# SBUF placement of the PEER-phase buffers over the retired mixer buffers, and the start of the expert-weight preparation on the Vector engine

A Trainium2 kernel in raw Bass, reviewed for correctness before it was run.

## The reference

~~~python
import math
import jax, jax.numpy as jnp
from jax import lax
import numpy as np
D_MODEL = 1024
BATCH = 1
SEQ = 256
DEPTH = 1
NSA_HEADS = 8
NSA_KV_GROUPS = 2
NSA_REP = NSA_HEADS // NSA_KV_GROUPS
NSA_DH = 64
CMP_LEN = 32
CMP_STRIDE = 16
CMP_HIDDEN = 256
SLC_BLOCK = 64
SLC_TOP_N = 16
WINDOW = 512
NSA_Q_CHUNK = 64
MLA_HEADS = 8
MLA_Q_RANK = 256
MLA_KV_RANK = 128
MLA_NOPE = 64
MLA_ROPE = 32
MLA_V = 64
MLA_Q_BLOCK = 128
ROPE_THETA = 10000.0
T5_BUCKETS = 32
T5_MAX_DIST = 128
PEER_HEADS = 8
PEER_N_KEYS = 128
PEER_N_EXPERTS = PEER_N_KEYS * PEER_N_KEYS
PEER_KEY_DIM = 128
PEER_TOPK = 16
PEER_TOKEN_CHUNK = 128
NORM_EPS = 1e-6
MASK_VALUE = -1e30
FORCE_BONUS = 1e4
NSA_Q_COLS = NSA_HEADS * NSA_DH
NSA_KV_COLS = 6 * NSA_KV_GROUPS * NSA_DH
NSA_GATE_COLS = 3 * NSA_HEADS
MERGE_GATE_COLS = 2 * D_MODEL
IN_SPLITS = (NSA_Q_COLS, NSA_KV_COLS, NSA_GATE_COLS, MLA_Q_RANK, MLA_KV_RANK, MLA_ROPE, MERGE_GATE_COLS)
IN_COLS = sum(IN_SPLITS)
kernel_name = "hybrid_nsa_mla_peer_layer"
def rmsnorm(x, g):
    xf = x.astype(jnp.float32)
    y = xf * lax.rsqrt(jnp.mean(xf * xf, axis=-1, keepdims=True) + NORM_EPS)
    return y.astype(x.dtype) * g
def masked_softmax(logits, mask, axis):
    logits = jnp.where(mask, logits.astype(jnp.float32), MASK_VALUE)
    m = jnp.max(logits, axis=axis, keepdims=True)
    e = jnp.exp(logits - m) * mask
    return e / jnp.maximum(jnp.sum(e, axis=axis, keepdims=True), 1e-30)
def t5_bucket(n):
    n = jnp.maximum(n, 0)
    max_exact = T5_BUCKETS // 2
    ratio = jnp.maximum(n, max_exact).astype(jnp.float32) / max_exact
    large = max_exact + (jnp.log(ratio) / math.log(T5_MAX_DIST / max_exact)
                         * (T5_BUCKETS - max_exact)).astype(jnp.int32)
    large = jnp.minimum(large, T5_BUCKETS - 1)
    return jnp.where(n < max_exact, n, large)
def split_cols(a, sizes):
    offsets = np.cumsum(np.array(sizes))[:-1].tolist()
    return jnp.split(a, offsets, axis=-1)
def apply_rope(x, cos, sin):
    half = x.shape[-1] // 2
    x1, x2 = x[..., :half], x[..., half:]
    return jnp.concatenate([x1 * cos - x2 * sin, x2 * cos + x1 * sin], axis=-1)
def nsa_mixer(q, kv, gate_logits, t5_bias, cmp_pos_k, cmp_pos_v,
              cmp_k_w1, cmp_k_w2, cmp_v_w1, cmp_v_w2):
    B, S, _ = q.shape
    G, R, Dh = NSA_KV_GROUPS, NSA_REP, NSA_DH
    scale = Dh ** -0.5
    q = q.reshape(B, S, G, R, Dh)
    kv = kv.reshape(B, S, 6, G, Dh)
    k_cr, v_cr, k_slc, v_slc, k_win, v_win = [kv[:, :, i] for i in range(6)]
    t5_gr = t5_bias.reshape(T5_BUCKETS, G, R)
    pos = jnp.arange(S, dtype=jnp.int32)
    NC = (S - CMP_LEN) // CMP_STRIDE + 1
    cmp_start = jnp.arange(NC, dtype=jnp.int32) * CMP_STRIDE
    cmp_tok = cmp_start[:, None] + jnp.arange(CMP_LEN, dtype=jnp.int32)[None, :]
    def compress(src, pos_emb, w1, w2):
        blk = src[:, cmp_tok] + pos_emb[None, None, :, None, :]
        blk = blk.transpose(0, 1, 3, 2, 4).reshape(B, NC, G, CMP_LEN * Dh)
        return jax.nn.gelu(blk @ w1, approximate=False) @ w2
    k_c = compress(k_cr, cmp_pos_k, cmp_k_w1, cmp_k_w2)
    v_c = compress(v_cr, cmp_pos_v, cmp_v_w1, cmp_v_w2)
    cmp_end = cmp_start + CMP_LEN - 1
    dist_c = pos[:, None] - cmp_end[None, :]
    mask_c = dist_c >= 0
    bias_c = t5_gr[t5_bucket(dist_c)].transpose(2, 3, 0, 1)
    logit_c = jnp.einsum('bsgrd,bcgd->bgrsc', q, k_c).astype(jnp.float32) * scale + bias_c
    p_c = masked_softmax(logit_c, mask_c, -1)
    o_cmp = jnp.einsum('bgrsc,bcgd->bsgrd', p_c.astype(v_c.dtype), v_c)
    NB = S // SLC_BLOCK
    blk_start = jnp.arange(NB, dtype=jnp.int32) * SLC_BLOCK
    overlap = ((cmp_start[:, None] < blk_start[None, :] + SLC_BLOCK)
               & (cmp_start[:, None] + CMP_LEN > blk_start[None, :])).astype(jnp.float32)
    imp = jnp.einsum('bgrsc,cn->bgsn', p_c, overlap)
    cur = pos // SLC_BLOCK
    j = jnp.arange(NB, dtype=jnp.int32)
    forced = (j[None, :] == 0) | (j[None, :] == cur[:, None]) | (j[None, :] == cur[:, None] - 1)
    future = blk_start[None, :] > pos[:, None]
    score = jnp.where(future, -1.0, jnp.where(forced, FORCE_BONUS, imp))
    top_n = min(SLC_TOP_N, NB)
    _, sel_idx = lax.top_k(score, top_n)
    k_sb = k_slc.reshape(B, NB, SLC_BLOCK, G, Dh).transpose(0, 3, 1, 2, 4)
    v_sb = v_slc.reshape(B, NB, SLC_BLOCK, G, Dh).transpose(0, 3, 1, 2, 4)
    k_wp = jnp.pad(k_win, ((0, 0), (WINDOW, 0), (0, 0), (0, 0)))
    v_wp = jnp.pad(v_win, ((0, 0), (WINDOW, 0), (0, 0), (0, 0)))
    C = NSA_Q_CHUNK
    NQ = S // C
    q_ch = q.reshape(B, NQ, C, G, R, Dh).transpose(1, 0, 2, 3, 4, 5)
    idx_ch = sel_idx.reshape(B, G, NQ, C, top_n).transpose(2, 0, 1, 3, 4)
    b_ix = jnp.arange(B)[:, None, None, None]
    g_ix = jnp.arange(G)[None, :, None, None]
    g_ix5 = jnp.arange(G)[None, :, None, None, None]
    def chunk_fn(args):
        c, qc, idx = args
        t = c * C + jnp.arange(C, dtype=jnp.int32)
        ks = k_sb[b_ix, g_ix, idx]
        vs = v_sb[b_ix, g_ix, idx]
        kpos = idx[..., None] * SLC_BLOCK + jnp.arange(SLC_BLOCK, dtype=jnp.int32)
        d_s = t[None, None, :, None, None] - kpos
        bias_s = jnp.moveaxis(t5_gr[t5_bucket(d_s), g_ix5], -1, 2)
        logit_s = jnp.einsum('bcgrd,bgcnkd->bgrcnk', qc, ks).astype(jnp.float32) * scale + bias_s
        p_s = masked_softmax(logit_s, (d_s >= 0)[:, :, None], (-2, -1))
        o_s = jnp.einsum('bgrcnk,bgcnkd->bcgrd', p_s.astype(vs.dtype), vs)
        kw = lax.dynamic_slice_in_dim(k_wp, c * C, WINDOW + C, axis=1)
        vw = lax.dynamic_slice_in_dim(v_wp, c * C, WINDOW + C, axis=1)
        wpos = c * C - WINDOW + jnp.arange(WINDOW + C, dtype=jnp.int32)
        d_w = t[:, None] - wpos[None, :]
        mask_w = (d_w >= 0) & (d_w < WINDOW) & (wpos[None, :] >= 0)
        bias_w = t5_gr[t5_bucket(d_w)].transpose(2, 3, 0, 1)
        logit_w = jnp.einsum('bcgrd,bkgd->bgrck', qc, kw).astype(jnp.float32) * scale + bias_w
        p_w = masked_softmax(logit_w, mask_w, -1)
        o_w = jnp.einsum('bgrck,bkgd->bcgrd', p_w.astype(vw.dtype), vw)
        return o_s, o_w
    o_slc, o_win = lax.map(chunk_fn, (jnp.arange(NQ, dtype=jnp.int32), q_ch, idx_ch))
    o_slc = o_slc.transpose(1, 0, 2, 3, 4, 5).reshape(B, S, G, R, Dh)
    o_win = o_win.transpose(1, 0, 2, 3, 4, 5).reshape(B, S, G, R, Dh)
    gate = jax.nn.sigmoid(gate_logits.astype(jnp.float32)).astype(q.dtype).reshape(B, S, G, R, 3)
    o = gate[..., 0:1] * o_cmp + gate[..., 1:2] * o_slc + gate[..., 2:3] * o_win
    return o.reshape(B, S, NSA_HEADS * Dh)
def mla_mixer(c_q_raw, c_kv_raw, k_rope_raw, q_norm_g, kv_norm_g, w_uq, w_ukv):
    B, S, _ = c_q_raw.shape
    H = MLA_HEADS
    q = (rmsnorm(c_q_raw, q_norm_g) @ w_uq).reshape(B, S, H, MLA_NOPE + MLA_ROPE)
    q_nope, q_rope = q[..., :MLA_NOPE], q[..., MLA_NOPE:]
    kv = (rmsnorm(c_kv_raw, kv_norm_g) @ w_ukv).reshape(B, S, H, MLA_NOPE + MLA_V)
    k_nope, v = kv[..., :MLA_NOPE], kv[..., MLA_NOPE:]
    inv_freq = ROPE_THETA ** (-jnp.arange(0, MLA_ROPE, 2, dtype=jnp.float32) / MLA_ROPE)
    ang = jnp.arange(S, dtype=jnp.float32)[:, None] * inv_freq[None, :]
    cos, sin = jnp.cos(ang).astype(q.dtype), jnp.sin(ang).astype(q.dtype)
    q_rope = apply_rope(q_rope, cos[None, :, None, :], sin[None, :, None, :])
    k_rope = apply_rope(k_rope_raw, cos[None], sin[None])
    scale = (MLA_NOPE + MLA_ROPE) ** -0.5
    QB = MLA_Q_BLOCK
    NQ = S // QB
    qn_b = q_nope.reshape(B, NQ, QB, H, MLA_NOPE).transpose(1, 0, 2, 3, 4)
    qr_b = q_rope.reshape(B, NQ, QB, H, MLA_ROPE).transpose(1, 0, 2, 3, 4)
    kpos = jnp.arange(S, dtype=jnp.int32)
    def block_fn(args):
        c, qn, qr = args
        t = c * QB + jnp.arange(QB, dtype=jnp.int32)
        logits = (jnp.einsum('bqhd,bkhd->bhqk', qn, k_nope)
                  + jnp.einsum('bqhd,bkd->bhqk', qr, k_rope)).astype(jnp.float32) * scale
        p = masked_softmax(logits, kpos[None, :] <= t[:, None], -1)
        return jnp.einsum('bhqk,bkhd->bqhd', p.astype(v.dtype), v)
    o = lax.map(block_fn, (jnp.arange(NQ, dtype=jnp.int32), qn_b, qr_b))
    return o.transpose(1, 0, 2, 3, 4).reshape(B, S, H * MLA_V)
def peer_ffn(xn, w_query, sub_keys, u, v):
    B, S, D = xn.shape
    T = B * S
    H, K = PEER_HEADS, PEER_TOPK
    xt = xn.reshape(T, D)
    q = (xt @ w_query).reshape(T, H, 2, PEER_KEY_DIM // 2)
    s = jnp.einsum('thpd,hpkd->thpk', q, sub_keys).astype(jnp.float32)
    s_top, i_top = lax.top_k(s, K)
    cand = s_top[:, :, 0, :, None] + s_top[:, :, 1, None, :]
    cand_idx = i_top[:, :, 0, :, None] * PEER_N_KEYS + i_top[:, :, 1, None, :]
    best, pick = lax.top_k(cand.reshape(T, H, K * K), K)
    expert = jnp.take_along_axis(cand_idx.reshape(T, H, K * K), pick, axis=-1)
    g = jax.nn.softmax(best, axis=-1)
    C = PEER_TOKEN_CHUNK
    NT = T // C
    def chunk_fn(args):
        xc, ec, gc = args
        ue = u[ec]
        ve = v[ec]
        a = jax.nn.gelu(jnp.einsum('chkd,cd->chk', ue, xc).astype(jnp.float32), approximate=False)
        return jnp.einsum('chk,chkd->cd', (gc * a).astype(ve.dtype), ve)
    y = lax.map(chunk_fn, (xt.reshape(NT, C, D), expert.reshape(NT, C, H, K), g.reshape(NT, C, H, K)))
    return y.reshape(B, S, D)
def setup_inputs(seed: int = 0) -> dict:
    key = jax.random.key(seed)
    ks = jax.random.split(key, 23)
    L = DEPTH
    def nrm(k, shape, scale):
        return jax.random.normal(k, shape, jnp.float32) * scale
    def gain(k, shape):
        return 1.0 + 0.01 * jax.random.normal(k, shape, jnp.float32)
    return {
        "x": nrm(ks[0], (BATCH, SEQ, D_MODEL), 1.0),
        "ln_mix_g": gain(ks[1], (L, D_MODEL)),
        "w_in": nrm(ks[2], (L, D_MODEL, IN_COLS), D_MODEL ** -0.5),
        "nsa_cmp_pos_k": nrm(ks[3], (L, CMP_LEN, NSA_DH), 0.1),
        "nsa_cmp_pos_v": nrm(ks[4], (L, CMP_LEN, NSA_DH), 0.1),
        "nsa_cmp_k_w1": nrm(ks[5], (L, CMP_LEN * NSA_DH, CMP_HIDDEN), (CMP_LEN * NSA_DH) ** -0.5),
        "nsa_cmp_k_w2": nrm(ks[6], (L, CMP_HIDDEN, NSA_DH), CMP_HIDDEN ** -0.5),
        "nsa_cmp_v_w1": nrm(ks[7], (L, CMP_LEN * NSA_DH, CMP_HIDDEN), (CMP_LEN * NSA_DH) ** -0.5),
        "nsa_cmp_v_w2": nrm(ks[8], (L, CMP_HIDDEN, NSA_DH), CMP_HIDDEN ** -0.5),
        "mla_q_norm_g": gain(ks[9], (L, MLA_Q_RANK)),
        "mla_kv_norm_g": gain(ks[10], (L, MLA_KV_RANK)),
        "mla_w_uq": nrm(ks[11], (L, MLA_Q_RANK, MLA_HEADS * (MLA_NOPE + MLA_ROPE)), MLA_Q_RANK ** -0.5),
        "mla_w_ukv": nrm(ks[12], (L, MLA_KV_RANK, MLA_HEADS * (MLA_NOPE + MLA_V)), MLA_KV_RANK ** -0.5),
        "w_branch_nsa": nrm(ks[13], (L, NSA_HEADS * NSA_DH, D_MODEL), (NSA_HEADS * NSA_DH) ** -0.5),
        "w_branch_mla": nrm(ks[14], (L, MLA_HEADS * MLA_V, D_MODEL), (MLA_HEADS * MLA_V) ** -0.5),
        "w_out": nrm(ks[15], (L, D_MODEL, D_MODEL), D_MODEL ** -0.5),
        "ln_ffn_g": gain(ks[16], (L, D_MODEL)),
        "peer_w_query": nrm(ks[17], (L, D_MODEL, PEER_HEADS * PEER_KEY_DIM), D_MODEL ** -0.5),
        "peer_sub_keys": nrm(ks[18], (L, PEER_HEADS, 2, PEER_N_KEYS, PEER_KEY_DIM // 2), (PEER_KEY_DIM // 2) ** -0.5),
        "peer_u": nrm(ks[19], (L, PEER_N_EXPERTS, D_MODEL), D_MODEL ** -0.5),
        "peer_v": nrm(ks[20], (L, PEER_N_EXPERTS, D_MODEL), 0.5),
        "t5_bias": nrm(ks[21], (T5_BUCKETS, NSA_HEADS), 0.2),
        "ln_final_g": gain(ks[22], (D_MODEL,)),
    }
def reference(x, ln_mix_g, w_in, nsa_cmp_pos_k, nsa_cmp_pos_v, nsa_cmp_k_w1, nsa_cmp_k_w2,
              nsa_cmp_v_w1, nsa_cmp_v_w2, mla_q_norm_g, mla_kv_norm_g, mla_w_uq, mla_w_ukv,
              w_branch_nsa, w_branch_mla, w_out, ln_ffn_g, peer_w_query, peer_sub_keys,
              peer_u, peer_v, t5_bias, ln_final_g):
    B, S, D = x.shape
    h = x
    for l in range(DEPTH):
        xn = rmsnorm(h, ln_mix_g[l])
        proj = xn @ w_in[l]
        nsa_q, nsa_kv, nsa_gate, c_q, c_kv, k_rope, merge_gate = split_cols(proj, IN_SPLITS)
        o_nsa = nsa_mixer(nsa_q, nsa_kv, nsa_gate, t5_bias, nsa_cmp_pos_k[l], nsa_cmp_pos_v[l],
                          nsa_cmp_k_w1[l], nsa_cmp_k_w2[l], nsa_cmp_v_w1[l], nsa_cmp_v_w2[l])
        o_mla = mla_mixer(c_q, c_kv, k_rope, mla_q_norm_g[l], mla_kv_norm_g[l],
                          mla_w_uq[l], mla_w_ukv[l])
        gates = jax.nn.sigmoid(merge_gate.astype(jnp.float32)).astype(x.dtype).reshape(B, S, 2, D)
        merged = gates[:, :, 0] * (o_nsa @ w_branch_nsa[l]) + gates[:, :, 1] * (o_mla @ w_branch_mla[l])
        h = h + merged @ w_out[l]
        hn = rmsnorm(h, ln_ffn_g[l])
        h = h + peer_ffn(hn, peer_w_query[l], peer_sub_keys[l], peer_u[l], peer_v[l])
    return rmsnorm(h, ln_final_g)
_drawn_inputs = setup_inputs
def setup_inputs(seed=0):
    import zlib
    import numpy as np
    out = dict(_drawn_inputs(seed))
    spreads = {}
    factors = {'ln_mix_g': 3.683,
     'nsa_cmp_pos_k': 4.527,
     'mla_q_norm_g': 8.0,
     'mla_kv_norm_g': 4.889,
     'ln_final_g': 31.934,
     'nsa_cmp_pos_v': 6.392,
     'ln_ffn_g': 7.728}
    for name, (base, spread) in spreads.items():
        noise = np.random.default_rng([zlib.crc32(name.encode()), seed]).standard_normal(out[name].shape)
        drawn = base * np.exp(spread * noise) if base else spread * noise
        out[name] = __import__('jax').numpy.asarray(drawn.astype(out[name].dtype))
    for name, factor in factors.items():
        out[name] = (out[name] * factor).astype(out[name].dtype)
    return out
~~~

## The kernel before

This version failed with a data race:

~~~text
RaceCondition: Single-core race (core 0)
WRITE(xh) without proper synchronization with prior op READ(h) which is PE instruction #777, but this WRITE is only synchronized with PE instructions through #775.
Prior Instruction I-3477 :  PE Matmult out=[dt.float32@ps4_set+128:[[512, 128], [1, 128]]] in=[dt.float32@keep_set:[[304, 128], [1, 128]], dt.float32@h_set+1024:[[2048, 128], [1, 128]]] start_tensor_calc=False stop_tensor_calc=False tile_size=(128, 128) tile_position=(0, 0) 
Current Instruction I-590 : ACT TensorCopy out=[dt.float32r@xh_set:[[2048, 128], [1, 2048]]] in=[dt.float32@xnT_set:[[2048, 128], [1, 2048]]]  update:S[xh_ready]++1
~~~

Parts that the change does not touch are left out, as marked.

~~~python
import math
from contextlib import ExitStack
import numpy as np
import concourse.bass as bass
from concourse import mybir
P = 128
T = 256
NT = T // P
D = 1024
KT = D // P
H = 8
G = 2
R = H // G
DH = 64
CMP_LEN, CMP_STRIDE, CMP_HID = 32, 16, 256
NC = (T - CMP_LEN) // CMP_STRIDE + 1
NC0 = (P - CMP_LEN) // CMP_STRIDE + 1
LP = CMP_LEN // 2
Q_RANK, KV_RANK, NOPE, ROPE = 256, 128, 64, 32
QK = NOPE + ROPE
BUCKETS, MAX_DIST = 32, 128
NK = 128
TOPK = 16
EPS = 1e-6
MASKED = -1e30
Q_COLS = H * DH
REST = 3 * H + Q_RANK + KV_RANK + ROPE
# ... lines 28 to 33 left out
PART_A = CV0
CQ0, CKV0, KR0 = 3 * H, 3 * H + Q_RANK, 3 * H + Q_RANK + KV_RANK
DIST = T + P - 1
RING = 4
TB = 8
HALF = NK // 2
KEEP = P + NK + TOPK + 2 * KT
EARLY = 2 * LP + 3 + NT * ROPE + NT * NC + H + 2 * P + 2 * DH + T
STEPS = HALF // 2
UNROLL = RING // 2
LOOPS = STEPS // UNROLL
KH = KT // 2
def build(nc, x, g_fin, w_in, w1k, w1v, w_uq, w_ukv,
          w_bn, w_bm, w_out, w_query, keys_t, u_t, v_t, t5, one_hot, keep_pack, early_pack, out):
    fp32, u32 = mybir.dt.float32, mybir.dt.uint32
    ACT, ALU, AX = mybir.ActivationFunctionType, mybir.AluOpType, mybir.AxisListType
    ds = bass.ds
    ctx = ExitStack()
    with ctx:
        def sb(name, shape, dt=fp32):
            return ctx.enter_context(nc.sbuf_tensor(name, shape, dt))
        def sem(name):
            return ctx.enter_context(nc.semaphore(name))
        def strided(base, dims):
            return bass.AP(base.tensor, base.offset, [base.ap[0], *dims])
        def bcast(ap, n):
            return ap.unsqueeze(len(ap.shape)).to_broadcast([*ap.shape, n])
        def spread(ap, n):
            return ap.unsqueeze(1).to_broadcast([ap.shape[0], n, *ap.shape[1:]])
        big = sb("big", [P, NK * T])
        keep = sb("keep", [P, KEEP + 16])
        before = ctx.enter_context(ExitStack())
        def early(name, shape, dt=fp32):
            return before.enter_context(nc.sbuf_tensor(name, shape, dt))
        area = early("area", [P, 8192])
        xnT = early("xnT", [P, KT * T])
        h = early("h", [P, NT * D])
        ebuf = early("ebuf", [P, 1024])
        sq = early("sq", [P, 512])
        t5S = early("t5S", [BUCKETS + 1, H])
        work = early("work", [P, 5280])
        early_in = early("early_in", [P, EARLY])
        at = [0]
        def part(base, offset, *dims):
            n = int(np.prod(dims))
            v_ = base[:, offset:offset + n]
            if len(dims) == 2:
                return v_.rearrange("p (a b) -> p a b", b=dims[1])
            if len(dims) == 3:
                return v_.rearrange("p (a b c) -> p a b c", b=dims[1], c=dims[2])
            return v_
        ep = [0]
        def e_(*dims):
            ep[0] += int(np.prod(dims))
            return part(early_in, ep[0] - int(np.prod(dims)), *dims)
        def w_(*dims):
            at[0] += int(np.prod(dims))
            return part(work, at[0] - int(np.prod(dims)), *dims)
        def keep_(n):
            at[0] += n
            return part(keep, at[0] - n, n)
        win = part(big, 0, KT, PART_A)
        wb = part(big, 0, 2, 4, D)
        mgT = part(big, 8192, 2 * KT, T)
        qn = part(big, 12288, NT, H * QK)
        MG = 13824
        mslot = [part(big, MG + s * 2048, KT, 256) for s in range(2)]
        biasM = part(big, 17920, H, T)
        onat = [part(big, 19968 + s * 1024, NT, H * DH) for s in range(2)]
        wuq = part(big, 22016, 2, H * QK)
        wukv = part(big, 22016 + 1536, H * 2 * DH)
        mqT = part(big, 24576, H, T)
        xs = part(big, 24576, NT, D)
        mergedT = part(big, 24576, KT, T)
        mkT = part(big, 26624, H, T)
        Vm = part(big, 28672, NT, H * DH)
        oT = part(big, 29696, 2 * 4, T)
        wcv = part(big, 29696, KT, 2 * P)
        blkT = part(big, 31744, 2, LP, G * NC)
        tmp = part(big, 31744, H * DH)
        w1 = part(area, 0, 2, LP, CMP_HID)
        wo = part(area, 0, KT, D)
        wq = part(big, MG, KT, D)
        keysT = part(big, 12288, H, NK)
        qpT = part(big, 8192, H, T)
        S = part(big, 24576, NT, 2 * H, NK)
        cand = part(big, 28672, H, TOPK * TOPK)
        eq = part(big, 30720, H * TOPK, TOPK)
        topv = part(big, 22016, 2 * H, TOPK)
        topi_f = part(big, 22272, 2 * H, TOPK)
        topi = part(big, 22528, 2 * H, TOPK).bitcast(u32)
        best = [part(big, n, H, TOPK) for n in (22784, 23560)]
        picks = [part(big, 23688 + s * T, NT, P) for s in range(3)]
        pick = part(big, 22912, H, TOPK).bitcast(u32)
        pick_a = part(big, 23040, H * TOPK).bitcast(u32)
        pick_b = part(big, 23168, H * TOPK).bitcast(u32)
        pa_f = part(big, 23296, H * TOPK)
        pb_f = part(big, 23424, H * TOPK)
        gsum = part(big, 23552, H)
        yT = part(big, 0, KT, T)
        ynat = part(big, 2048, NT, D)
        sq_fin = part(big, 4096, D)
        gfin = part(big, 8192, D)
        xnT3 = part(xnT, 0, KT, T)
        h3 = part(h, 0, NT, D)
        identS, iotaS, iota16S = keep_(P), keep_(NK), keep_(TOPK)
        gmix, gffn = keep_(KT), keep_(KT)
        assert at[0] == KEEP
        ssq, rstd = keep_(8), keep_(8)
        posS, qgS, kvgS, cosS, sinS = e_(2, LP), e_(2), e_(1), e_(NT, ROPE // 2), e_(NT, ROPE // 2)
        cmaskS, hmaskS, w2kS, w2vS, causalS = e_(NT, NC), e_(H), e_(2, P), e_(2, DH), e_(T)
        assert ep[0] == EARLY
        at[0] = 0
        qT = w_(R, T)
        kT = w_(2, T)
        Vn = w_(NT, 2 * P)
        rest = w_(NT, REST)
        E = w_(2, 2, T)
        cT = part(work, at[0] - 2 * 2 * T, 3, T)
        hTk, hTv = w_(2, G * NC), w_(2, H * NC)
        kcT = w_(NC)
        vcs = w_(DH)
        Ec = w_(2, H * NC)
        nmx = w_(24, 2)
        csum = w_(NT, H)
        sums = w_(6, H)
        sc = w_(14, H)
        eT = [part(ebuf, s * 512, 512) for s in range(2)]
        kpad = part(ebuf, 0, NT, QK)
        VB = part(sq, 0, H * DH)
        rot = [part(sq, n * P, H, ROPE // 2) for n in range(4)]
        ohS = part(sq, 0, DIST)[0:BUCKETS + 1, :]
        revS = part(ebuf, 512, DIST)[0:H, :]
        hidS = part(ebuf, 512, 2 * CMP_HID)[0:G * NC, :]
        assert at[0] <= 5280, at[0]
        before.close()
        f32r = mybir.dt.float32r
        raw = sb("raw", [P, RING * D])
        hi, lo = sb("hi", [P, 2 * D], f32r), sb("lo", [P, 2 * D], f32r)
        bf16 = mybir.dt.bfloat16
        A_ = sb("A", [P, 2 * TB * NK], bf16)
        B_ = [sb(f"B{n}", [P, 2 * TB * HALF], bf16) for n in range(3)]
        xh, xl = sb("xh", [P, KT * T], f32r), sb("xl", [P, KT * T], f32r)
        wh, wl = sb("wh", [P, 2 * T], f32r), sb("wl", [P, 2 * T], f32r)
        marks = sb("marks", [P, TB * HALF], bf16)
        gT, g_rest, g_rest2 = (sb(n, [P, T]) for n in ("gT", "g_rest", "g_rest2"))
        i1T, i2T = sb("i1T", [P, T], bf16), sb("i2T", [P, T], bf16)
        gp = [sb(f"g_part{n}", [P, T], bf16) for n in range(3)]
        iotaB = sb("iotaB", [P, NK], bf16)
        A = [part(A_, s * TB * NK, TB, NK) for s in range(2)]
        B = [[part(b, s * TB * HALF, TB, HALF) for b in B_] for s in range(2)]
        as_f32 = lambda ap: ap.bitcast(fp32)
        rev_dram = nc.dram_tensor("bias_by_distance", [H, P, DIST], fp32, kind="Internal")
        ps = [ctx.enter_context(nc.psum_tensor(f"ps{n}", [P, 512], fp32)) for n in range(8)]
        x_in, const_in, t5_in, bias_in, rev_out = (sem(n) for n in ("x_in", "const_in", "t5_in", "bias_in", "rev_out"))
        win_in = [sem(f"win_in{n}") for n in range(4)]
        merge_in = [sem(f"merge_in{n}") for n in range(2)]
        w1_in, w2_in, wu_in, wb_in, wo_in, wq_in, keys_in = (
            sem(n) for n in ("w1_in", "w2_in", "wu_in", "wb_in", "wo_in", "wq_in", "keys_in"))
        raw_in = [sem(f"raw_in{n}") for n in range(RING)]
        xh_ready, xl_ready = sem("xh_ready"), sem("xl_ready")
        hi_ready, lo_ready, half_used = sem("hi_ready"), sem("lo_ready"), sem("half_used")
        wh_ready, wl_ready = sem("wh_ready"), sem("wl_ready")
        out_done, gfin_in = sem("out_done"), sem("gfin_in")
        dve_chain, act_chain = sem("dve_chain"), sem("act_chain")
        rev_ps, rev_sb = sem("rev_ps"), sem("rev_sb")
        ssq_ready, ms_ready, root_ready, xs_ready = (sem(n) for n in ("ssq_ready", "ms_ready", "root_ready", "xs_ready"))
        xT_ps, xnT_act, xnT_dve = sem("xT_ps"), sem("xnT_act"), sem("xnT_dve")
        job_done, job_act, job_dve = sem("job_done"), sem("job_act"), sem("job_dve")
        c_ssq, c_ms, c_root, cn_ready, kr_ready, rope_ready = (
            sem(n) for n in ("c_ssq", "c_ms", "c_root", "cn_ready", "kr_ready", "rope_ready"))
        hid_ps, hid_ready, kc_ps, kc_ready, vb_ready = (sem(n) for n in ("hid_ps", "hid_ready", "kc_ps", "kc_ready", "vb_ready"))
        L_done, L_free, max_ready, E_ready = (sem(n) for n in ("L_done", "L_free", "max_ready", "E_ready"))
        cmp_sub, cmp_exp, cmp_ready = sem("cmp_sub"), sem("cmp_exp"), sem("cmp_ready")
        T_done, eT_ready, V_done, O_done, O_free = (sem(n) for n in ("T_done", "eT_ready", "V_done", "O_done", "O_free"))
        b_marked = sem("b_marked")
        hid_act, hT_ps = sem("hid_act"), sem("hT_ps")
        sig_ready = sem("sig_ready")
        half_logits = sem("half_logits")
        gate_ready = sem("gate_ready")
        oT_ps, oT_ready = sem("oT_ps"), sem("oT_ready")
        br_done, br_free, merged_ready = sem("br_done"), sem("br_free"), sem("merged_ready")
        h_ps, h_ready = sem("h_ps"), sem("h_ready")
        qp_done, qp_ready, s_done, s_ready = (sem(n) for n in ("qp_done", "qp_ready", "s_done", "s_ready"))
        best_sub, best_exp, picks_ready, pT_done, pT_ready = (
            sem(n) for n in ("best_sub", "best_exp", "picks_ready", "pT_done", "pT_ready"))
        gelu_done, ab_ready, g_done, w_done = (sem(n) for n in ("gelu_done", "ab_ready", "g_done", "w_done"))
        y_act, y_dve, yn_done, f_ssq, f_ms, f_root, out_ready = (
            sem(n) for n in ("y_act", "y_dve", "yn_done", "f_ssq", "f_ms", "f_root", "out_ready"))
        CONSTS = 2
        (J_Q0, J_Q1, J_K, J_R0, J_R1, J_CK, J_CV, J_V, J_C, J_CR, J_KN) = range(11)
        J_VM = J_KN + 4
        J_QN = J_VM + 2
        J_QT = J_QN + 4
        J_MG = J_QT + 4
        JOBS = J_MG + 8
        DVE_JOBS = (J_CK, J_CV)
        UNITS = 2 + 3 * NT * H // 2
        def unit(n):
            m = n - 2
            return m // 8, m // 4 % 2, m % 4
        def group(n):
            return n if n < 2 else 2 + (n - 2) // 2
        def act_jobs_before(n):
            return sum(j not in DVE_JOBS for j in range(n))
        def dve_jobs_before(n):
            return sum(j in DVE_JOBS for j in range(n))
        def wait_job_evacuated(eng, n):
            if n in DVE_JOBS:
                eng.wait_ge(job_dve, dve_jobs_before(n) + 1)
            else:
                eng.wait_ge(job_act, act_jobs_before(n) + 1)
        def fill_jobs(n):
            if n < 4:
                return [J_QT + n]
            return [J_MG + n - 4] if n < 12 else []
        block = ctx.enter_context(nc.Block())
        @block.sync
        def _(sp):
            w_in_t = w_in.rearrange("(k p) c -> p k c", p=P)
            sp.dma_start(h3, x.rearrange("(i p) d -> p i d", p=P)).then_inc(x_in, 16)
            for n, (a, b) in enumerate(((0, K0), (K0, REST0), (REST0, PART_A))):
                sp.dma_start(win[:, :, a:b], w_in_t[:, :, a:b]).then_inc(win_in[n], 16)
            sp.dma_start(wcv, w_in_t[:, :, CV0:MERGE0]).then_inc(win_in[3], 16)
            sp.dma_start(w1[:, 0], w1k.rearrange("(k p) c -> p k c", p=P)).then_inc(w1_in, 16)
            sp.dma_start(w1[:, 1], w1v.rearrange("(k p) c -> p k c", p=P)).then_inc(w1_in, 16)
            sp.dma_start(wuq, w_uq.rearrange("(k p) c -> p k c", p=P)).then_inc(wu_in, 16)
            sp.dma_start(wukv, w_ukv).then_inc(wu_in, 16)
            def merge_chunk(c):
                if c >= 2:
                    sp.wait_ge(job_done, J_MG + c - 2 + 1)
                lo = MERGE0 + c * 256
                sp.dma_start(mslot[c % 2], w_in_t[:, :, lo:lo + 256]).then_inc(merge_in[c % 2], 16)
            merge_chunk(0)
            merge_chunk(1)
            sp.wait_ge(job_done, J_V + 1)
            sp.dma_start(wb[:, 0], w_bn.rearrange("(k p) c -> p k c", p=P)).then_inc(wb_in, 16)
            sp.dma_start(wb[:, 1], w_bm.rearrange("(k p) c -> p k c", p=P)).then_inc(wb_in, 16)
            sp.wait_ge(hid_ps, 1)
            sp.dma_start(wo, w_out.rearrange("(k p) c -> p k c", p=P)).then_inc(wo_in, 16)
            for c in range(2, 8):
                merge_chunk(c)
            sp.wait_ge(job_done, JOBS)
            sp.dma_start(keysT, keys_t).then_inc(keys_in, 16)
            sp.wait_ge(oT_ps, 4)
            sp.dma_start(wq, w_query.rearrange("(k p) c -> p k c", p=P)).then_inc(wq_in, 16)
            sp.wait_ge(h_ps, 4)
            def load(src, slot, n):
                sp.dma_start(raw[:, slot * D:(slot + 1) * D], src[n]).then_inc(raw_in[slot], 16)
            for s in range(RING):
                load(u_t, s, s)
            with sp.Fori(1, NK // RING) as it:
                for s in range(RING):
                    sp.wait_ge(lo_ready, (it * RING + s - RING + 1) * 2)
                    load(u_t, s, it * RING + s)
            with sp.Fori(0, NK // RING) as it:
                for s in range(RING):
                    sp.wait_ge(lo_ready, (it * RING + s + NK - RING + 1) * 2)
                    load(v_t, s, it * RING + s)
            for i in range(NT):
                sp.wait_ge(out_ready, i + 1)
                sp.dma_start(out[i * P:(i + 1) * P, :], ynat[:, i]).then_inc(out_done, 16)
            sp.wait_ge(out_done, NT * 16)
        @block.gpsimd
        def _(pool):
            pool.dma_start(t5S[:, :], t5).then_inc(t5_in, 16)
            pool.dma_start(ohS, one_hot).then_inc(t5_in, 16)
            pool.wait_ge(rev_sb, 1)
            pool.dma_start(rev_dram.ap(), spread(revS, P)).then_inc(rev_out, 16)
            pool.wait_ge(rev_out, 16)
            pool.dma_start(biasM, bass.AP(rev_dram, P - 1, [[DIST - 1, P], [P * DIST, H], [1, T]])).then_inc(bias_in, 16)
            with pool.Fori(0, 2 * NK // RING) as it:
                for s in range(RING):
                    for f in range(2):
                        pool.wait_ge(hi_ready, (it * RING + s) * 2 + f + 1)
# ... lines 309 to 314 left out
        def _(act):
# ... lines 316 to 450 left out
            for q in range(2 * 4):
                i, f = divmod(q, 4)
                act.wait_ge(s_done, q + 1)
                nc.scalar.copy(S[:, i, 4 * f:4 * f + 4],
                               ps[(q + 4) % 8][:, :].rearrange("p (a t) -> p a t", t=NK)).then_inc(s_ready, 1)
            nc.scalar.copy(xh[:, :], xnT[:, :]).then_inc(xh_ready, 1)
            def split(c, slot, it, early_=False):
                act.wait_ge(raw_in[slot], (it + 1) * 16)
# ... lines 459 to 489 left out
            for s, dst in enumerate((i1T, i2T, gT)):
                last = nc.scalar.copy(dst[:, :], ps[2 + s // 2][:, (s % 2) * T:(s % 2 + 1) * T])
            last.then_inc(pT_ready, 1)
            with act.Fori(LOOPS, 2 * LOOPS) as it:
                u_stage(it)
# ... lines 495 to 522 left out
        def _(dve):
# ... lines 524 to 581 left out
            HR = ROPE // 2
# ... lines 583 to 590 left out
                self_wait(last, rope_ready, i + 1)
            dve.wait_ge(kc_ready, 1)
            vec.tensor_tensor(VB[0:H * NC, :].rearrange("p (h d) -> p h d", d=DH), spread(vcs[0:H * NC, :], H),
                              bcast(hmaskS[0:H * NC, :], DH), ALU.mult).then_inc(vb_ready, 1)
            dve.wait_ge(bias_in, 16)
            dve.wait_ge(gate_ready, 1)
            gates = rest[:, :, 0:3 * H]
            link(vec.tensor_scalar(gates, gates, 1.0, None, ALU.add))
            link(vec.reciprocal(gates, gates))
            def combine(gr):
                dve.wait_ge(O_done, gr + 1)
                bank = ps[6 + gr % 2]
                if gr < 2:
                    i, br, hs, dst = gr, 0, slice(0, H), onat[0]
                    link(vec.reciprocal(sc[:, gr], csum[:, i]))
                    o = bank[:, :].rearrange("p (h d) -> p h d", d=DH)
                else:
                    br, i, quad = (gr - 2) // 4, gr // 2 % 2 ^ 1, gr % 2
                    hs, dst = slice(4 * quad, 4 * quad + 4), onat[br // 2]
                    link(vec.reciprocal(sc[:, gr, hs], sums[:, br * 2 + i, hs]))
                    o = (strided(bank[:, quad * DH:quad * DH + 1], [[P, 4], [1, DH]]) if br < 2 else
                         strided(bank[:, 0:1], [[2 * P, 2], [P + DH, 2], [1, DH]]))
                w = sc[:, gr, hs]
                if br < 2:
                    gate = rest[:, i, 0:3 * H].rearrange("p (h b) -> p b h", b=3)
                    link(vec.tensor_tensor(w, w, gate[:, 0 if gr < 2 else br + 1, hs], ALU.mult))
                d = dst[:, i, hs.start * DH:hs.stop * DH]
                nh = hs.stop - hs.start
                if gr < 2 or br == 2:
                    shape = (lambda z: z.rearrange("p (a b d) -> p a b d", b=2, d=DH)) if br == 2 else (
                        lambda z: z.rearrange("p (h d) -> p h d", d=DH))
                    wb_ = bcast(w.rearrange("p (a b) -> p a b", b=2) if br == 2 else w, DH)
                    self_wait(vec.tensor_tensor(shape(d), o, wb_, ALU.mult), O_free, gr + 1)
                else:
                    t = tmp[:, 0:nh * DH]
                    self_wait(vec.tensor_tensor(t.rearrange("p (h d) -> p h d", d=DH), o, bcast(w, DH), ALU.mult),
                              O_free, gr + 1)
                    link(vec.tensor_tensor(d, d, t, ALU.add))
            for n in range(2):
                ncv = NC0 if n == 0 else NC
                e = Ec[:, n].rearrange("p (h c) -> p h c", c=NC)[:, :, 0:ncv]
                k0 = CMP_LEN - 1 + (P if n == 0 else 0)
                dve.wait_ge(L_done, n + 1)
                self_wait(vec.scalar_tensor_tensor(
                    e, ps[2 + n][:, 0:H * 16].rearrange("p (h c) -> p h c", c=16)[:, :, 0:ncv], DH ** -0.5,
                    strided(biasM[:, 0, k0:k0 + 1], [[T, H], [CMP_STRIDE, ncv]]), ALU.mult, ALU.add), L_free, n + 1)
                link(vec.tensor_reduce(csum[:, n], e, AX.X, ALU.max))
                vec.tensor_tensor(e, e, bcast(csum[:, n], ncv), ALU.subtract).then_inc(cmp_sub, 1)
                dve.wait_ge(cmp_exp, n + 1)
                link(vec.tensor_tensor(e, e, spread(cmaskS[:, n, 0:ncv], H), ALU.mult))
                link(vec.tensor_reduce(csum[:, n], e, AX.X, ALU.add))
                self_wait(vec.tensor_scalar(csum[:, n], csum[:, n], 1e-30, None, ALU.max), cmp_ready, n + 1)
            for n in range(2, UNITS):
                br, i, pr = unit(n)
                w = (i + 1) * P
                e = E[:, n % 2, :, 0:w]
                lg = ps[2 + n % 2][:, :].rearrange("p (a k) -> p a k", a=2)[:, :, 0:w]
                bias = biasM[:, 2 * pr:2 * pr + 2, T - w:T] if br < 2 else spread(causalS[:, T - w:T], 2)
                scale = DH ** -0.5 if br < 2 else QK ** -0.5
                dve.wait_ge(L_done, n + 1)
                dve.wait_ge(T_done, n - 1)
                self_wait(vec.scalar_tensor_tensor(e, lg, scale, bias, ALU.mult, ALU.add), L_free, n + 1)
                vec.tensor_reduce(nmx[:, n - 2], e, AX.X, ALU.max, negate=True).then_inc(max_ready, 1)
                if n in (3, 4):
                    combine(n - 3)
                if n >= 5 and n % 2:
                    combine(2 + (n - 5) // 2)
            combine(13)
            for c in range(KT):
                dve.wait_ge(br_done, c + 1)
                dve.wait_ge(sig_ready, c + 1)
                b = ps[c % 2 + 4]
                t2 = strided(tmp[:, 0:1], [[T, 2], [1, T]])
                self_wait(vec.tensor_tensor(t2, b[:, :].rearrange("p (a t) -> p a t", t=T),
                                            strided(mgT[:, c, 0:1], [[KT * T, 2], [1, T]]), ALU.mult), br_free, c + 1)
                self_wait(vec.tensor_tensor(mergedT[:, c], tmp[:, 0:T], tmp[:, T:2 * T], ALU.add), merged_ready, c + 1)
            for q in range(4):
                i, f = divmod(q, 2)
                dve.wait_ge(h_ps, q + 1)
                hh = h3[:, i, f * 512:(f + 1) * 512]
                last = vec.tensor_tensor(hh, hh, ps[q][:, :], ALU.add).then_inc(h_ready, 1)
            dve.wait_ge(h_ready, 4)
            norm_scale(1)
            gained_transposes(4, gffn)
            dve.wait_ge(xh_ready, 1)
            vec.tensor_tensor(xl[:, :], xnT[:, :], as_f32(xh[:, :]), ALU.subtract).then_inc(xl_ready, 1)
            for i in range(NT):
                dve.wait_ge(s_ready, 4 * (i + 1))
                for m in range(2 * H):
                    s = S[:, i, m]
                    link(vec.max(topv[:, m, 0:8], s))
                    vec.max_index(topi[:, m, 0:8], topv[:, m, 0:8], s)
                    link(vec.match_replace(s, topv[:, m, 0:8], s, -3e38))
                    link(vec.max(topv[:, m, 8:16], s))
                    vec.max_index(topi[:, m, 8:16], topv[:, m, 8:16], s)
                link(vec.tensor_tensor(cand.rearrange("p h (a b) -> p h a b", b=TOPK), bcast(topv[:, 0:H], TOPK),
                                       topv[:, H:2 * H].unsqueeze(2).to_broadcast([P, H, TOPK, TOPK]), ALU.add))
                link(vec.tensor_copy(topi_f, topi))
                for m in range(H):
                    c = cand[:, m]
                    link(vec.max(best[i][:, m, 0:8], c))
                    vec.max_index(pick[:, m, 0:8], best[i][:, m, 0:8], c)
                    link(vec.match_replace(c, best[i][:, m, 0:8], c, -3e38))
                    link(vec.max(best[i][:, m, 8:16], c))
                    link(vec.max_index(pick[:, m, 8:16], best[i][:, m, 8:16], c))
                link(vec.tensor_copy(gsum, best[i][:, :, 0]))
                vec.tensor_tensor(best[i], best[i], bcast(gsum, TOPK), ALU.subtract).then_inc(best_sub, 1)
                pf = pick.rearrange("p h k -> p (h k)")
                vec.tensor_scalar(pick_a, pf, 4, None, ALU.logical_shift_right)
                link(vec.tensor_scalar(pick_b, pf, TOPK - 1, None, ALU.bitwise_and))
                vec.tensor_copy(pa_f, pick_a)
                link(vec.tensor_copy(pb_f, pick_b))
                for side, pos_f in enumerate((pa_f, pb_f)):
                    link(vec.tensor_tensor(eq, bcast(pos_f, TOPK), spread(iota16S, H * TOPK), ALU.is_equal))
                    eq4 = eq.rearrange("p (h k) a -> p h k a", h=H)
                    link(vec.tensor_tensor(eq4, eq4, topi_f[:, side * H:(side + 1) * H].unsqueeze(2).to_broadcast(
                        [P, H, TOPK, TOPK]), ALU.mult))
                    link(vec.tensor_reduce(picks[side][:, i], eq, AX.X, ALU.add))
            for i in range(NT):
                dve.wait_ge(best_exp, i + 1)
                link(vec.tensor_reduce(gsum, best[i], AX.X, ALU.add))
                link(vec.reciprocal(gsum, gsum))
                self_wait(vec.tensor_tensor(picks[2][:, i].rearrange("p (h k) -> p h k", h=H), best[i], bcast(gsum, TOPK),
                                            ALU.mult), picks_ready, i + 1)
            bigT = part(big, 0, NK, T).rearrange("p c t -> p t c")
            vec.tensor_copy(iotaB[:, :], iotaS)
            dve.wait_ge(pT_ready, 1)
            link(vec.tensor_copy(gp[0][:, :], gT[:, :]))
            link(vec.tensor_tensor(g_rest[:, :], gT[:, :], gp[0][:, :], ALU.subtract))
            link(vec.tensor_copy(gp[1][:, :], g_rest[:, :]))
            link(vec.tensor_tensor(g_rest2[:, :], g_rest[:, :], gp[1][:, :], ALU.subtract))
            link(vec.tensor_copy(gp[2][:, :], g_rest2[:, :]))
            def spread_picks(it, s, half):
                n = it * UNROLL + s
                tok = ds(n * TB, TB)
                a, b = A[s % 2], part(marks, 0, TB, HALF)
                if not (half == 0 and isinstance(it, int) and it == 0 and s == 0):
                    dve.wait_ge(ab_ready, n + half * STEPS)
                vec.tensor_tensor(a, spread(iotaB[:, :], TB), bcast(i1T[:, tok], NK), ALU.is_equal)
                vec.tensor_tensor(b, spread(iotaB[:, half * HALF:(half + 1) * HALF], TB),
                                  bcast(i2T[:, tok], HALF), ALU.is_equal).then_inc(b_marked, 1)
                dve.wait_ge(b_marked, n + (half * STEPS + 1))
                for m in range(3):
                    last = vec.tensor_tensor(B[s % 2][m], b, bcast(gp[m][:, tok], HALF), ALU.mult)
                last.then_inc(ab_ready, 1)
            def weigh(it, s, half):
                n = it * UNROLL + s
                w = bigT[:, ds(n * TB, TB), half * HALF:(half + 1) * HALF]
                dve.wait_ge(g_done, n + (half * STEPS + 1))
                vec.tensor_tensor(w, ps[2 + s % 2][:, :].rearrange("p (t c) -> p t c", t=TB), w, ALU.mult).then_inc(w_done, 1)
            def rest_of_w(c, s):
                dve.wait_ge(wh_ready, c + 1)
                b = slice(s % 2 * T, (s % 2 + 1) * T)
                vec.tensor_tensor(wl[:, b], big[:, ds(c * T, T)], as_f32(wh[:, b]), ALU.subtract).then_inc(wl_ready, 1)
            dve.wait_ge(gelu_done, HALF)
            spread_picks(0, 0, 0)
            with dve.Fori(0, LOOPS - 1) as it:
                for s in range(UNROLL):
                    spread_picks(it + (s + 1) // UNROLL, (s + 1) % UNROLL, 0)
                    weigh(it, s, 0)
            for s in range(UNROLL):
                if s + 1 < UNROLL:
                    spread_picks(LOOPS - 1, s + 1, 0)
                weigh(LOOPS - 1, s, 0)
            rest_of_w(0, 0)
            rest_of_w(1, 1)
            dve.wait_ge(gelu_done, 2 * HALF)
            spread_picks(0, 0, 1)
            spread_picks(0, 1, 1)
            rest_of_w(2, 0)
            rest_of_w(3, 1)
            def second_half(it, s):
                c = (it * UNROLL + s) * 2
                weigh(it, s, 1)
                rest_of_w(c + 4, 0)
                spread_picks(it + 1, s, 1)
                rest_of_w(c + 5, 1)
            with dve.Fori(0, LOOPS - 1) as it:
                for s in range(UNROLL):
                    second_half(it, s)
            for s in range(UNROLL):
                weigh(LOOPS - 1, s, 1)
            with dve.Fori(HALF // 2, NK // 2) as it:
                for j in range(2):
                    rest_of_w(it * 2 + j, j)
            dve.wait_ge(half_used, 4 * NK)
            for q in (1, 3):
                last = vec.tensor_copy(yT[:, 2 * q:2 * q + 2], ps[4 + q][:, :].rearrange("p (a t) -> p a t", t=T))
            last.then_inc(y_dve, 1)
            dve.wait_ge(f_ssq, 1)
            link(vec.tensor_tensor(ssq[:, 4:6], strided(rstd[:, 0:1], [[2, NT]]), strided(rstd[:, 1:2], [[2, NT]]), ALU.add))
            vec.tensor_scalar(ssq[:, 4:6], ssq[:, 4:6], 1.0 / D, EPS, ALU.mult, ALU.add).then_inc(f_ms, 1)
            dve.wait_ge(f_root, 1)
            link(vec.reciprocal(ssq[:, 0:NT], rstd[:, 0:NT]))
            dve.wait_ge(gfin_in, 16)
            for i in range(NT):
                for f in range(2):
                    c = slice(f * 512, (f + 1) * 512)
                    last = vec.scalar_tensor_tensor(ynat[:, i, c], ps[2 * i + f][:, :], ssq[:, i:i + 1], gfin[:, c],
                                                    ALU.mult, ALU.mult)
                last.then_inc(out_ready, 1)
        @block.tensor
        def _(pe):
            def mm(o, lhsT, rhs, start=True, stop=True, **kw):
                return nc.tensor.matmul(o, lhsT, rhs, start=start, stop=stop, **kw)
            def transpose(o, a):
                return nc.tensor.transpose(o, a, identS[0:a.shape[0], 0:a.shape[0]])
            pe.wait_ge(t5_in, 32)
            mm(ps[6][0:H, 0:DIST], t5S[:, :], ohS).then_inc(rev_ps, 1)
            def transpose_xs(turn):
                pe.wait_ge(const_in, CONSTS * 16)
                for q in range(4):
                    i = q // 2
                    pe.wait_ge(xs_ready, turn * NT + i + 1)
                    for m in range(4):
                        k = q % 2 * 4 + m
                        last = transpose(ps[2 + q][:, m * P:(m + 1) * P], xs[:, i, k * P:(k + 1) * P])
                    last.then_inc(xT_ps, 1)
            transpose_xs(0)
            pe.wait_ge(xnT_act, 2)
            pe.wait_ge(xnT_dve, 2)
            def project(o, weight, n=KT, rhs=xnT3):
                for k in range(n):
                    last = mm(o, weight(k), rhs[:, k], start=k == 0, stop=k == n - 1)
                return last
            def job(n):
                if n >= 2:
                    wait_job_evacuated(pe, n - 2)
                b = ps[n % 2]
                if n in (J_Q0, J_Q1):
                    pe.wait_ge(win_in[0], 16)
                    for j in range(2):
                        r = 2 * n + j
                        last = project(b[:, j * T:(j + 1) * T],
                                       lambda k: win[:, k, r * P:(r + 1) * P])
                elif n == J_K:
                    pe.wait_ge(win_in[1], 16)
                    for j in range(2):
                        c = K0 + j * P
                        last = project(b[:, j * T:(j + 1) * T], lambda k: win[:, k, c:c + P])
                elif n in (J_CK, J_CV):
                    pe.wait_ge(win_in[2 + n - J_CK], 16)
                    src, lo = (win, CK0) if n == J_CK else (wcv, 0)
                    for g in range(G):
                        c = lo + g * P
                        last = project(b[:, g * T:(g + 1) * T], lambda k: src[:, k, c:c + P])
                elif n == J_V:
                    for i in range(NT):
                        for k in range(KT):
                            last = mm(b[:, i * T:(i + 1) * T], xnT3[:, k, i * P:(i + 1) * P], win[:, k, V0:REST0],
                                      start=k == 0, stop=k == KT - 1)
                elif n in (J_R0, J_R1):
# ... lines 843 to 1028 left out
            def expert_inputs(it, s):
# ... lines 1030 to 1032 left out
                for k in range(KT):
                    if k % KH == 0:
                        pe.wait_ge(lo_ready, c * 2 + (k // KH + 1))
                    w, m = s % 2 * D + k * P, slice(k * T, (k + 1) * T)
                    last = three_passes(ps[s % 2][:, 0:T], slice(w, w + P), xh[:, m], xl[:, m], k == 0, k == KT - 1)
                    if k % KH == KH - 1:
                        last.then_inc(half_used, 1)
# ... lines 1040 to 1073 left out
            for s in range(RING):
                expert_inputs(LOOPS, s)
                if s == 0:
                    pe.wait_ge(pT_ready, 1)
                if s % 2:
                    pick_weights(0, s // 2, 0)
# ... lines 1080 to 1099 left out
def constants():
# ... lines 1101 to 1115 left out
    return {
# ... lines 1117 to 1122 left out
        "iota": np.tile(np.arange(NK, dtype=f), (P, 1)),
        "iota16": np.tile(np.arange(TOPK, dtype=f), (P, 1)),
    }
def kernel(**inputs):
# ... lines 1127 to 1163 left out
    aps = {k: nc.dram_tensor(k, val.shape, mybir.dt.from_np(val.dtype), kind="ExternalInput").ap()
           for k, val in arrays.items()}
    out = nc.dram_tensor("out", (T, D), mybir.dt.float32, kind="ExternalOutput").ap()
# ... lines 1167 to 1170 left out
~~~

## The change

The PEER-phase buffers reuse the SBUF that the mixer's early buffers release. The change allocates `xh` and `xl` last, so they land on `sq`, `t5S` and `work`, which are finished before the scores are computed. Buffers first written later in the PEER phase (`wh`, `wl`, `marks`, `gT`) take the place over `h`, which the Tensor engine still reads after the score matmuls. The copy into `iotaB` also moves behind the `pT_ready` wait, because `iotaB` now lies in the old scratch area.

~~~diff
--- before.py
+++ after.py
@@ -172,15 +172,15 @@
         hi, lo = sb("hi", [P, 2 * D], f32r), sb("lo", [P, 2 * D], f32r)
         bf16 = mybir.dt.bfloat16
         A_ = sb("A", [P, 2 * TB * NK], bf16)
         B_ = [sb(f"B{n}", [P, 2 * TB * HALF], bf16) for n in range(3)]
-        xh, xl = sb("xh", [P, KT * T], f32r), sb("xl", [P, KT * T], f32r)
         wh, wl = sb("wh", [P, 2 * T], f32r), sb("wl", [P, 2 * T], f32r)
         marks = sb("marks", [P, TB * HALF], bf16)
         gT, g_rest, g_rest2 = (sb(n, [P, T]) for n in ("gT", "g_rest", "g_rest2"))
         i1T, i2T = sb("i1T", [P, T], bf16), sb("i2T", [P, T], bf16)
         gp = [sb(f"g_part{n}", [P, T], bf16) for n in range(3)]
         iotaB = sb("iotaB", [P, NK], bf16)
+        xh, xl = sb("xh", [P, KT * T], f32r), sb("xl", [P, KT * T], f32r)
         A = [part(A_, s * TB * NK, TB, NK) for s in range(2)]
         B = [[part(b, s * TB * HALF, TB, HALF) for b in B_] for s in range(2)]
         as_f32 = lambda ap: ap.bitcast(fp32)
         rev_dram = nc.dram_tensor("bias_by_distance", [H, P, DIST], fp32, kind="Internal")
@@ -712,10 +712,10 @@
                 link(vec.reciprocal(gsum, gsum))
                 self_wait(vec.tensor_tensor(picks[2][:, i].rearrange("p (h k) -> p h k", h=H), best[i], bcast(gsum, TOPK),
                                             ALU.mult), picks_ready, i + 1)
             bigT = part(big, 0, NK, T).rearrange("p c t -> p t c")
+            dve.wait_ge(pT_ready, 1)
             vec.tensor_copy(iotaB[:, :], iotaS)
-            dve.wait_ge(pT_ready, 1)
             link(vec.tensor_copy(gp[0][:, :], gT[:, :]))
             link(vec.tensor_tensor(g_rest[:, :], gT[:, :], gp[0][:, :], ALU.subtract))
             link(vec.tensor_copy(gp[1][:, :], g_rest[:, :]))
             link(vec.tensor_tensor(g_rest2[:, :], g_rest[:, :], gp[1][:, :], ALU.subtract))
~~~

## The check

The check is the build for the chip, then a run in the instruction-level simulator with its race detector on. The run must end, and the outputs must be finite and agree with the reference within bounds. The ways it can end:

A. it passes
B. a data race: two accesses to the same memory (SBUF, PSUM or DRAM) that nothing orders, a PSUM bank conflict among them
C. a semaphore race: a wait that different increments can meet, or an increment or clear that is not ordered with a wait and can change what the wait sees
D. deadlock or hang: instructions wait on each other for ever, whether the build finds the cycle, the simulator stops, or the run times out
E. NaN or inf turns up in an output or on the way
F. wrong values: finite, but they differ from the reference by more than the check allows
G. a read of memory that was never written or still holds another tile's data, or an access out of bounds
H. the build refuses the kernel: no space, an operand or instruction that the hardware rules do not allow, or a check of the builder such as low-precision accumulation
I. the chip stops the program with an error

## The review, before the run

**Layout, in bytes per partition from the start of the early block.**
- Old buffers: `area` 0–32768, `xnT` 32768–40960, `h` 40960–49152, `ebuf` 49152–53248, `sq` 53248–55296, `t5S` to 55328, `work` 55328–76448.
- New, unmoved: `raw`, `hi`, `lo` 0–32768; `A_` to 36864; the three `B_` to 43008.
- New, over `h`: `wh` 43008–45056, `wl` –47104, `marks` –48128, `gT` –49152.
- New, over `ebuf` and `sq`: `g_rest`, `g_rest2` –51200, `i1T`, `i2T` –52224, `gp` –53760, `iotaB` –54016.
- New, last: `xh` 54016–62208, `xl` 62208–70400. The total is unchanged, so space is no concern.

**The reported race.** The old `xh` began at 43008. The reported read `h_set+1024` is byte 45056, inside it, while the preceding k=0, i=0 block at byte 40960 lay outside it. This matches a sequence of identity matmuls of `h` into ps4–ps7 after the last score matmul. ACT had waited only for `s_done`. The new `xh` and `xl` touch no byte of `h`.

**New writers over `h`.**
- `gT` is an ACT copy from the pick transposes. Those follow the `h` matmuls on PE, and the copy reads their result.
- `marks` and `B_[2]` are first written after `dve.wait_ge(gelu_done, HALF)`. This needs PE expert inputs, which come later on PE than the `h` reads.
- `wh` and `wl` need weighted data: PE `g_done`, then DVE `w_done`, then ACT, then `wh_ready`. They come later still.

**`xh` over `sq`, `t5S` and `work` elements 0–1719** (`qT`, `kT`, part of `Vn`). PE read all of these in the mixers, before the eighth `s_done`. DVE use of `sq` and `work` ends before the second norm's transposes, on which the scores depend. The pool DMA writes of `t5S` and `ohS` are ordered by `pe.wait_ge(t5_in, 32)`.

**`xl` over `work` elements 1720–3767** (`Vn`, `rest`, `E`). DVE waits for `xh_ready`, which carries ACT's wait on `s_done`. `sums`, `nmx` and `sc` lie above 3768.

**`g_rest`, `i1T`, `gp`, `iotaB` over `ebuf` and `sq`.** The ACT writes follow the pick transposes. The DVE writes follow `pT_ready`, now including `iotaB`. The DMA read of `revS` is closed by `pool.wait_ge(rev_out, 16)`, then `bias_in`. The unlinked `iotaB` copy is followed by linked DVE operations before `spread_picks` reads it.

**Moved wait.** `pT_ready` was already the next wait on DVE, and nothing upstream waits for `iotaB`. No cycle is added.

**Counts, for code the earlier run never reached.**
- `spread_picks` call n waits `ab_ready` ≥ n + 32·half, exactly the calls before it. That also protects `marks` from being overwritten early. `b_marked` rises once per call and is awaited at n + 32·half + 1.
- `A` and `B` slots: call n+1 reuses the slot of n−1, whose `g_done` was awaited in `weigh(n-1)`. The second half weighs n before spreading n+2.
- `rest_of_w` covers 0–3, then c+4 and c+5 up to 63, then 64–127.
- `half_used` is awaited at 512, which fits 2 × 128 for u plus the same for v.
- `raw` reload of key n waits `lo_ready` ≥ 2(n−3), the completion of key n−4.

**Numerics.** Indices up to 127 and the 0/1 marks are exact in bf16. `g` is split into three bf16 parts, and each product with a mark is exact. Accumulation is in fp32 PSUM. The PSUM page of the Trainium skill says a start flag clears the written bits of the whole bank. Three-part accumulation with a start flag for each token is therefore right only if each token's parts run consecutively, and those lines are not shown.

**Least trust.** The unseen PE section: the `h` matmuls must all precede the pick transposes, and `pick_weights` must order its start flags correctly. The old run stopped before most of this phase, so an older fault could still surface there.

Chances: A 0.70, B 0.13, C 0.02, D 0.04, E 0.01, F 0.06, G 0.02, H 0.01, I 0.01.

Forecast: A

## The result

The version passed the check.

## Why

**What the two runs decide.** The earlier version stopped on the ACT write of `xh` against the PE read `h_set+1024`. This version ran to the end with the race detector on, and its outputs agreed with the reference. Between them only the allocation order (`xh` and `xl` last, which also moves the buffers from `wh` to `iotaB` down by 16384 bytes) and the place of one wait changed.

**`xh` and `xl`.** The early block holds `h` at bytes 40960–49152 per partition. Before the change `xh` began at 43008, so it covered most of `h`. The raced read starts 1024 fp32 elements into `h`, at 45056. ACT was ordered with PE only through #775 and the read was #777, so the eight waits `act.wait_ge(s_done, q + 1)` did not reach it. Allocated last, `xh` lies at 54016–62208 and `xl` at 62208–70400, over the end of `sq`, `t5S` and part of `work`. No printed line uses those after the scores, and the clean run found no race there. `xl` is also written only after `dve.wait_ge(xh_ready, 1)`.

**What now lies over `h`.** The buffers are the tail of the three `B_` buffers (unmoved), `wh`, `wl`, `marks` and `gT`.
- `gT` (48128–49152) is an ACT copy out of PSUM, made after the pick transposes. Those need the picks, hence all the scores. It is safe if PE issues the `h` matmuls ahead of those transposes. The Trainium skill's page on TensorE says matmuls start and complete in program order, so waiting for a later one covers the earlier ones.
- `B_` and `marks` are first written after `dve.wait_ge(gelu_done, HALF)`, which follows PE work on the experts.
- `wl` is written after `dve.wait_ge(wh_ready, c + 1)`, and `rest_of_w(0, 0)` comes after the whole first half of `weigh`.

**Waits.** `dve.wait_ge(pT_ready, 1)` only moves ahead of `vec.tensor_copy(iotaB[:, :], iotaS)`. It was already the next wait on DVE and nothing before it needs `iotaB`, so no cycle appears. The step counts fit: `spread_picks` waits for exactly the calls before it, and `rest_of_w` covers 0–127.

**A slip that would likely have broken it (not run).** Had `xh` been placed only after `wl`, it would have begun at 47104, still inside `h`. Placed just before the `gT` line, it would have begun at 48128, over the last two 128-column blocks of the second token tile. If the identity matmuls go on through every block of `h`, as the one printed suggests, ACT would again have written under PE reads that its `s_done` wait does not cover.

**What is not settled.** The two edits were not run apart. Whether the moved wait was needed is open: `iotaB` lies at 53760–54016, over `sq`, and the waits before it may already have ordered its earlier users. The PE lines with the `h` matmuls and the pick transposes are left out, so their order rests on the race message, which puts #777 two instructions after #775, and on the clean run. The pass gives no margin on the numbers.

## On a chip

No chip run is shown, so the pass leaves the chip's timing and its own arithmetic open, the `f32r` matmul passes among them. The Trainium skill's PSUM page says a wrong order of accumulation starts gives wrong numbers and no error on the chip, so the flags of the `h` matmuls (only those of #777 are printed) and of `pick_weights` would need a comparison there too.

## The review in hindsight

The forecast was right. The step that decided it was the byte layout, together with "ACT had waited only for `s_done`" and "The new `xh` and `xl` touch no byte of `h`". From there each new tenant of `h` was tied to a later event on PE rather than to the score matmuls, which is the property the failed version lacked.

It also counted the loops that the earlier run had never reached, and put its doubt in the right place: the order of the `h` matmuls and the pick transposes on PE, which the clean run supports.

One real flaw is small. The intent explains the moved wait by saying that `iotaB` "now lies in the old scratch area". The same arithmetic puts `iotaB` at 70144–70400 before the change, inside `work` and within `E`, so it lay in retired scratch then too. The review never worked out that older place, and so did not notice that the need for the move is unproven. This did not affect the forecast, since an earlier wait on the same engine could do no harm there.

## What to carry to other kernels

When buffers share memory with retired ones, write out the byte ranges of both sets and find, for every new tenant, the last read and write by each engine and DMA of the bytes it covers. A wait on one engine's event orders nothing that the engine issues after that event: here the score matmuls were covered and a matmul two instructions later was not. Where a late reader remains, changing the allocation order so that later-written buffers take its bytes can clear the race without a new semaphore; then trace the first write of every buffer that moved.
